# A change to a kernel

A Trainium2 kernel in Tile for eight cores. Each change is traced through the code before it is run; then its result is given, and at the end why.

## The inputs

From the reference program:

~~~python
D_MODEL = 1024
BATCH = 1
SEQ = 512
DEPTH = 2
CHUNK = 64
N_A = DEPTH - DEPTH // 2
N_B = DEPTH // 2
EPS = 1e-6
DN_HEADS = 8
DN_HEAD_DIM = 128
DN_W = DN_HEADS * DN_HEAD_DIM
DN_CONV = 4
SW_Q_HEADS = 16
SW_KV_HEADS = 2
SW_HEAD_DIM = 64
SW_W = SW_Q_HEADS * SW_HEAD_DIM
SW_KV_W = SW_KV_HEADS * SW_HEAD_DIM
WINDOW = 128
WINDOW_CHUNKS = WINDOW // CHUNK
MEM_LEN = 256
MEM_HEADS = 4
MEM_HEAD_DIM = 128
MEM_W = MEM_HEADS * MEM_HEAD_DIM
D_FF = -(-8 * D_MODEL // (3 * 256)) * 256
A_IN = 4 * DN_W + 2 * DN_HEADS + MEM_W
A_OUT = DN_W + MEM_W
B_IN = SW_W + MEM_W
B_OUT = SW_W + MEM_W
kernel_name = 'yoco_gated_deltanet_swa_sink_alibi_memory'
~~~

## The kernel

This version passes the check below. Parts that the changes do not touch are left out, as marked.

~~~python
from concourse import mybir
import concourse.bass as bass
AF = mybir.ActivationFunctionType
ALU = mybir.AluOpType
AX = mybir.AxisListType
BF = mybir.dt.bfloat16
HF = mybir.dt.float16
F32 = mybir.dt.float32
I32 = mybir.dt.int32
ENGINES = {mybir.EngineType.Activation, mybir.EngineType.SP, mybir.EngineType.PE, mybir.EngineType.DVE,
           mybir.EngineType.Pool}
GROUPS = [list(range(8))]
EPS = 1e-6
NL = "natural_log_exp_and_others"
ET_SET = "exp_and_others"
CORES = ("core_a", "core_b", "hbm")
KO = (0, 1, 4, 5, 2, 3, 6, 7)
AG2 = "R p f -> S p R f"
AG3 = "R p k f -> S p k R f"
A2A = "R p S f -> S p R f"
def input_shard_spec():
    return {
        "x": (None, CORES, None),
        "w_mem_kv": (None, None, CORES),
        "w_down": (None, CORES, None),
        "a_A_log": (None, CORES),
        "a_dt_bias": (None, CORES),
    }
def kernel(tc, ins, outs):
    nc = tc.nc
    with tc.sbuf_pool(name="sb", bufs=1) as pool, tc.psum_pool(name="pp", bufs=8) as pp:
        with tc.manual_schedule(engines=ENGINES):
            _body(tc, nc, pool, pp, ins, outs[0])
def _body(tc, nc, pool, pp, ins, out):
    V, S, PE, G, SP = nc.vector, nc.scalar, nc.tensor, nc.gpsimd, nc.sync
    count = [0]
    cur_pool = [pool]
    F5 = ("f5", 4)
    G1 = ("g1", 4)
    TAGS = {"hall": 6, "xall": ("hall", 6), "part": ("hall", 6), "rx": ("hall", 6),
            "w4": 4, "wproj": 4, "wgu": 1, "wdn": 1, "wout": 1,
            "xrow": 2, "hT": 3, "BT": 6, "X": 4, "XT": 4, "Y": 4,
            "junk": 2, "hb": 2, "ffna": 3, "ffnt": F5, "ffnu": F5,
            "bqr": F5, "bqln": F5, "kTt": F5, "qTt": F5, "vTt": F5, "zTt": F5, "kln": F5, "kr": F5, "Gm": F5,
            "dg": F5, "mj": 1, "prob": ("b10", 3), "probn": ("b10", 3), "pT": ("b10", 3),
            "lr": 2, "rz": 2, "so": 2, "ge": 1,
            "kraw": G1, "kg": G1, "ksq": G1, "db": G1, "sqk": G1, "W0": G1, "kst": G1, "ETr": G1, "vst": G1, "wn": G1, "un": G1, "R": G1,
            "mqsq": 1, "mqn": 1, "mqT": 1, "mpe": 1, "mpn": 1, "mpT": 1, "mo": 2}
    MAIN = {"hall", "xall", "part", "rx", "w4", "wproj", "wgu", "wdn", "wout", "xrow", "hT", "junk", "hb",
            "mqsq", "mqn", "mqT", "mpe", "mpn", "mpT", "mo", "mqss", "mqln", "mqrs", "mnm", "msm", "mrc", "ss", "ln", "rs"}
    def sb(shape, dt=BF, name=None, main=False):
        count[0] += 1
        kw = {}
        if name in TAGS:
            v = TAGS[name]
            kw = dict(tag=v[0], bufs=v[1]) if isinstance(v, tuple) else dict(tag=name, bufs=v)
        p = pool if main or name in MAIN else cur_pool[0]
        return p.tile(list(shape), dt, name="%s_%d" % (name or "t", count[0]), **kw)
    def mb(shape, dt=BF, name=None):
        return sb(shape, dt, name, main=True)
    class Scope:
        def __init__(self, name):
            self.cm = tc.sbuf_pool(name=name, bufs=1)
            cur_pool[0] = self.cm.__enter__()
        def close(self):
            self.cm.__exit__(None, None, None)
            cur_pool[0] = pool
    def ps(shape, dt=F32):
        return pp.tile(list(shape), dt, name="bank", tag="bank")
    def act(out_, in_, func, **kw):
        return S.activation(out_, in_, func, **kw)
    def exchange(pieces, kind, pattern, between=None):
        with tc.collective(replica_groups=GROUPS, shared_outs=[o for o, _ in pieces], sems=len(pieces)) as cc:
            incs = []
            for sem, (o, i) in zip(cc.sems, pieces):
                if callable(i):
                    i = i()
                incs.append(cc.remote_dma_broadcast_einops(o, i, remote_sem=sem, **{kind: pattern}))
            if between is not None:
                between()
            for sem, inc, (o, _) in zip(cc.sems, incs, pieces):
                cc.wait_inc(sem, inc, acquire=[o])
    def gate(dst, src):
        G.tensor_copy(dst, src)
    x0 = sb([128, 512], BF, "x0")
    xin = ins["x"][0]
    SP.dma_start(out=x0[0:64, :], in_=xin[:, 0:512])
    S.dma_start(out=x0[64:128, :], in_=xin[:, 512:1024])
    vecA = sb([8, 128], BF, "vecA")
    S.dma_start(out=vecA[:], in_=ins["a_norm"][0].rearrange("(k c) -> k c", c=128))
    S.preload_act_table_set(NL)
    pid_sp = SP.partition_id()
    pid_v = V.partition_id()
    vecs = [sb([40, 128], BF, "vecB"), sb([64, 128], BF, "vecC"), sb([16, 128], BF, "vecD")]
    rows = {}
    r0 = [0, 0, 0]
    def vec(b, key, src, n, eng=SP):
        eng.dma_start(out=vecs[b][r0[b]:r0[b] + n, :], in_=src)
        rows[key] = (b, r0[b])
        r0[b] += n
# ... lines 101 to 107 left out
    def load_proj(w, j):
        SP.dma_start(out=w[:], in_=win[:, :, bass.ds(pid_sp * 128 + j * 1024, 128)])
    mem = sb([128, 2, 1024], BF, "w4")
    SP.dma_start(out=mem[:], in_=ins["mem"][0].rearrange("(t p) d -> p t d", p=128))
# ... lines 112 to 114 left out
    for j in range(3):
        vec(0, "conv%d" % j, ins["a_conv"][0][:, bass.ds(pid_sp * 128 + j * 1024, 128)], 4)
    vec(0, "mk", ins["mem_k_norm"][:, :], 2)
    alog = sb([128, 2], BF, "alog")
# ... lines 119 to 125 left out
    V.tensor_tensor(out=xr[:], in0=ii[:], in1=jj[:], op=ALU.bitwise_xor)
    xrf = mb([128, 128], F32, "xrf")
    V.tensor_copy(xrf[:], xr[:])
    dif = mb([128, 128], F32, "dif")
    V.tensor_tensor(out=dif[:], in0=ii[:], in1=jj[:], op=ALU.subtract)
    pows = mb([128, 2], F32, "pows")
    G.memset(pows[:, 0:1], -0.5)
    G.memset(pows[:, 1:2], 0.5)
    def pool_pow(o, i, e):
        G.tensor_tensor(out=o, in0=i, in1=pows[:, e:e + 1].to_broadcast([128, i.shape[-1]]), op=ALU.pow)
# ... lines 136 to 138 left out
    V.tensor_copy(identb[:], ident32[:])
    identh = mb([128, 128], HF, "identh")
    V.tensor_copy(identh[:], ident32[:])
    pairsum = mb([128, 128], F32, "pairsum")
    V.scalar_tensor_tensor(pairsum[:], xrf[:], 64.0, ident32[:], ALU.is_equal, ALU.add)
    epst = mb([128, 1], F32, "epst")
    V.memset(epst[:], EPS)
    ones128 = mb([128, 128], BF, "ones128")
    V.memset(ones128[:], 1.0 / 128.0)
# ... lines 148 to 150 left out
    G.memset(warmt[:], 0.0)
    def warm(n, cols=512):
        p = ps([128, 512])
        for i in range(n):
            PE.matmul(p[:, 0:cols], lhsT=warmt[:, 0:128], rhs=warmt[:, 0:cols], start=True, stop=True)
    def halves(t):
        return [t[:, 0:256], t[:, 256:512]]
    def row_norm(xs):
        ss = sb([128, 2], F32, "ss")
        for a in range(2):
            junk = sb([128, 256], BF, "junk")
            act(junk[:], xs[a], AF.Square, accum_out=ss[:, a:a + 1])
        p = ps([128, 1])
        for a in range(2):
            PE.matmul(p[:], lhsT=pairsum[:], rhs=ss[:, a:a + 1], start=(a == 0), stop=(a == 1))
        ln = sb([128, 1], F32, "ln")
        act(ln[:], p[:], AF.Ln, scale=1.0 / 1024.0, bias=epst[:])
        rs = sb([128, 1], F32, "rs")
        act(rs[:], ln[:], AF.Exp, scale=-0.5)
        pts = []
        for a in range(2):
            hb = sb([128, 256], HF, "hb")
            V.tensor_scalar(hb[:], xs[a], rs[:], None, ALU.mult)
            pt = ps([128, 2, 128], HF)
            for j in range(2):
                PE.transpose(pt[:, j, :], hb[:, j * 128:(j + 1) * 128], identh[:])
            pts.append(pt)
        return pts
    def add_halves(o, p, x):
        for a in range(2):
            V.tensor_tensor(out=halves(o)[a], in0=halves(p)[a], in1=halves(x)[a], op=ALU.add)
    def kpos(k):
        return (k % 4) // 2 * 4 + k // 4 * 2 + k % 2
    def gain_out(pts, g):
        h = sb([128, 8, 64], HF, "hT")
        gv = g.rearrange("p (h a b) -> p a b h", h=2, a=2)
        for a in range(2):
            V.tensor_tensor(
                out=h[:, a * 4:(a + 1) * 4, :].rearrange("p (h b) q -> p b h q", h=2),
                in0=pts[a][:].rearrange("p b (h q) -> p b h q", h=2),
                in1=gv[:, a].unsqueeze(3).to_broadcast([128, 2, 2, 64]), op=ALU.mult)
        return h
    def gather(h, between=None):
        a = [sb([128, 4, 512], HF, "hall") for _ in range(2)]
        exchange([(a[n][:].rearrange("p k (r f) -> p k r f", r=8), h[:, n * 4:n * 4 + 4, :]) for n in range(2)],
                 "repeat", AG3, between)
        return lambda k: a[kpos(k) // 4][:, kpos(k) % 4, :]
    ones32 = mb([128, 128], F32, "ones32")
    V.memset(ones32[:], 1.0)
# ... lines 200 to 202 left out
    V.tensor_scalar(negm[:], dif[:], 0.0, -1e30, ALU.is_lt, ALU.mult)
    blk64s = mb([128, 128], BF, "blk64s")
    V.tensor_scalar(blk64s[:], xrf[:], 64.0, 1.0 / 64.0, ALU.is_lt, ALU.mult)
    xm = mb([128, 128], F32, "xm")
    V.scalar_tensor_tensor(xm[:], dif[:], 0.0, xrf[:], ALU.is_gt, ALU.mult)
# ... lines 208 to 212 left out
    def level_consts(ls):
        for l in ls:
            ge = sb([128, 128], F32, "ge")
            V.tensor_scalar(ge[:], xm[:], float(2 ** l), None, ALU.is_ge)
            m = mb([128, 128], HF, "lmask")
            V.scalar_tensor_tensor(m[:], xm[:], float(2 ** (l + 1)), ge[:], ALU.is_lt, ALU.mult)
            lmask.append(m)
    level_consts(range(2))
    pva = ps([128, 8], BF)
# ... lines 222 to 226 left out
    def load_cols(b):
        p = ps([128, r0[b]], BF)
        PE.transpose(p[:], vecs[b][0:r0[b], :], identb[0:r0[b], 0:r0[b]])
        vcs[b] = mb([128, r0[b]], F32, "vc")
        V.tensor_copy(vcs[b][:], p[:])
    def col(key, n=1, off=0):
        b, r = rows[key]
        return vcs[b][:, r + off:r + off + n]
    scope = Scope("a")
    load_cols(2)
# ... lines 237 to 244 left out
    for t in range(2):
        mj = sb([128, 1024], BF, "mj")
        act(mj[:], mem[:, t, :], AF.Square, accum_out=mss[:, t:t + 1])
    mln = sb([128, 2], F32, "mln")
    act(mln[:], mss[:], AF.Ln, scale=1.0 / 1024.0, bias=epst[:])
    act(mrs[:], mln[:], AF.Exp, scale=-0.5)
    warm(2)
    def during_gather():
        gate(wk[0:1, 0, 0:1], h0[0:1, 0, 0:1])
        for name in ("k", "q", "v"):
            xp = sb([128, 515], HF, name + "pad")
            G.memset(xp[:, 0:3], 0.0)
            xpads.append(xp)
        for t in range(2):
            pm = ps([128, 8, 128], BF)
# ... lines 260 to 262 left out
        mev = sb([128, 2], F32, "mev")
        V.tensor_scalar(mev[:], mss[:], EPS / 1024.0, EPS * EPS, ALU.mult, ALU.add)
        V.tensor_tensor(out=mevb[:], in0=onesb[:].unsqueeze(1).to_broadcast([128, 2, 128]),
                        in1=mev[:].unsqueeze(2).to_broadcast([128, 2, 128]), op=ALU.mult)
        load_cols(0)
        for k in range(8):
            V.tensor_scalar(wmg[:, 0, k, :], wmem[:, 0, k, :], col("mem_norm0", 1, k), None, ALU.mult)
            act(wmg[:, 1, k, :], wmem[:, 1, k, :], AF.Copy, scale=col("mem_norm1", 1, k))
        pk = ps([128, 2, 256])
        for i in range(2):
            for k in range(8):
                PE.matmul(pk[:, i, :], lhsT=wmg[:, i, k, :], rhs=memT[:, k, :], start=(k == 0), stop=(k == 7))
        for j in (1, 0, 2):
            G.tensor_tensor(
                out=dconv[:, j * 4:(j + 1) * 4, :],
                in0=identb[:].unsqueeze(1).to_broadcast([128, 4, 128]),
                in1=col("conv%d" % j, 4).unsqueeze(2).to_broadcast([128, 4, 128]), op=ALU.mult)
        level_consts(range(2, 7))
        ksq = sb([128, 2, 256], BF, "ksq")
# ... lines 282 to 286 left out
    def mem_keys():
        kraw, kg, ksq = pkh
        pks = ps([128, 2, 256])
        for i in range(2):
            PE.matmul(pks[:, i, :], lhsT=ones128[:], rhs=ksq[:, i, :], start=True, stop=False)
            for t in range(2):
                PE.matmul(pks[:, i, t * 128:(t + 1) * 128], lhsT=mevb[:, t, :], rhs=identb[:], start=False, stop=(t == 1))
        kln = sb([128, 2, 256], F32, "kln")
        act(kln[:], pks[:], AF.Ln)
        kr = sb([128, 2, 256], F32, "kr")
        act(kr[:], kln[:], AF.Exp, scale=-0.5)
        kr_.append(kr)
    def mem_keys2():
        kraw, kg, ksq = pkh
        pv = ps([128, 2, 2, 128], HF)
        for i in range(2):
            for t in range(2):
                PE.transpose(pv[:, i, t, :], kraw[:, i, t * 128:(t + 1) * 128], identh[:])
        for i in range(2):
            act(kg[:, i, :], kraw[:, i, :], AF.Copy, scale=col("mk", 1, i))
        G.tensor_tensor(out=kvsel[:, 0, :, :], in0=kg[:], in1=kr_[0][:], op=ALU.mult)
        return pv
    def mem_values(pv):
        for t in range(2):
            act(kvsel[:, 1, :, t * 128:(t + 1) * 128], pv[:, :, t, :], AF.Copy, scale=mrs[:, t:t + 1])
    def mem_send():
        kvmine = sb([128, 2, 256], HF, "kvmine")
        V.tensor_copy(kvmine[:].unsqueeze(1), kvsel[:, bass.ds(pid_v // 4, 1), :, :])
        exchange([(mkv[:].rearrange("p r i c -> p r (i c)"), kvmine[:].rearrange("p i c -> p (i c)"))], "repeat", AG2,
                 lambda: load_rest(kvmine[0:1, 0, 0:1]))
# ... lines 317 to 336 left out
    sinkb = mb([128, 8], BF, "sinkb")
    for e in range(2):
        SP.dma_start(out=sinkb[e * 64:(e + 1) * 64, :], in_=ins["b_sinks"][:, e * 8:(e + 1) * 8].to_broadcast([64, 8]))
    def load_ffn(i, after=None):
        w = sb([128, 2, 8, 352], BF, "wgu")
        if after is not None:
            gate(w[0:1, 0, 0, 0:1], after)
        src = ins["w_gate_up"][i].rearrange("(k p) n -> p k n", p=128)
        for g in range(2):
            SP.dma_start(out=w[:, g, :, :], in_=src[:, :, bass.ds(pid_sp * 352 + g * 2816, 352)])
        d = sb([128, 3, 1024], BF, "wdn")
        SP.dma_start(out=d[:, 0:2, :], in_=ins["w_down"][i][0:256, :].rearrange("(k p) n -> p k n", p=128))
        SP.dma_start(out=d[0:96, 2, :], in_=ins["w_down"][i][256:352, :])
        return w, d
    wout, ffnw, wqb = [], [], []
    wkv = mb([128, 8, 256], BF, "wkv")
    winb = ins["b_w_in"][0].rearrange("(k p) n -> p k n", p=128)
    def load_rest(after):
        w = sb([128, 12, 1024], BF, "wout")
        wout.append(w)
        gate(w[0:1, 8, 0:1], after)
        src = ins["a_w_out"][0].rearrange("(k p) n -> p k n", p=128)
        for a in (2, 0, 1):
            SP.dma_start(out=w[:, a * 4:(a + 1) * 4, :], in_=src[:, a * 4:(a + 1) * 4, :])
        ffnw.append(load_ffn(0))
        SP.dma_start(out=wkv[:], in_=ins["w_kv"][:, :].rearrange("(k p) n -> p k n", p=128))
        SP.dma_start(out=wmq[1][:], in_=winb[:, :, 1024:1536])
    mkv = mb([128, 8, 2, 256], HF, "mkv")
    def bc4(t):
        return t.unsqueeze(2).to_broadcast([128, 4, 128])
    def c4(t):
        return t.rearrange("p (c i) -> p c i", c=4)
    def rep4(t):
        return t.unsqueeze(1).to_broadcast([128, 4, 128])
    def project(w, p=None, part=(0, 8)):
        p = ps([128, 512]) if p is None else p
        for n in range(*part):
            k = KO[n]
            PE.matmul(p[:], lhsT=w[:, k, :], rhs=hall(k), start=(n == 0), stop=(n == 7))
        return p
    def silu_tanh(p, name):
        t = sb([128, 512], F32, name + "t")
        act(t[:], p[:], AF.Tanh, scale=0.5)
        return t
    def silu2(p, name, t=None):
        t = silu_tanh(p, name) if t is None else t
        o = sb([128, 512], HF, name)
        V.scalar_tensor_tensor(o[:], t[:], 1.0, p[:], ALU.add, ALU.mult)
        return o
    def conv(j, xp, pc=None, taps=(0, 4)):
        pc = ps([128, 512]) if pc is None else pc
        for tap in range(*taps):
            PE.matmul(pc[:], lhsT=dconv[:, j * 4 + tap, :], rhs=xp[:, tap:tap + 512], start=(tap == 0), stop=(tap == 3))
        return pc
# ... lines 391 to 423 left out
    dg = sb([128, 4, 128], F32, "dg")
    V.tensor_tensor(out=dg[:], in0=rep4(ident32[:]), in1=bc4(gc[:]), op=ALU.mult)
# ... lines 426 to 430 left out
    V.tensor_tensor(out=db[:], in0=rep4(identh[:]), in1=bc4(beta[:]), op=ALU.mult)
# ... lines 432 to 441 left out
    def hs(h):
        return slice(h * 256, h * 256 + 256)
    def cs(h):
        return slice(2 * h, 2 * h + 2)
# ... lines 446 to 454 left out
        V.tensor_tensor(out=sqk[:, hs(h)], in0=kT[:, hs(h)], in1=kT[:, hs(h)], op=ALU.mult)
    for h in range(2):
        Gm = sb([128, 2, 128], F32, "Gm")
        V.tensor_tensor(out=Gm[:], in0=pG[:, cs(h), :], in1=negm[:].unsqueeze(1).to_broadcast([128, 2, 128]), op=ALU.add)
# ... lines 459 to 476 left out
    MT = sb([128, 4, 128], HF, "MT")
    def level_mask(l, eng, parts=1):
        b = sb([128, 4, 128], HF, "BT")
        n = 4 // parts
        for a in range(parts):
            eng.tensor_tensor(out=b[:, a * n:(a + 1) * n, :], in0=MT[:, a * n:(a + 1) * n, :],
                              in1=lmask[l][:].unsqueeze(1).to_broadcast([128, n, 128]), op=ALU.mult)
        return b
# ... lines 485 to 487 left out
    for h in range(2):
        for c in (2 * h, 2 * h + 1):
            V.scalar_tensor_tensor(W0[:, c, :], pB[:, c, :], rinv[:, c:c + 1], ETs[h][:, c - 2 * h, :], ALU.mult, ALU.mult)
        V.tensor_tensor(out=MT[:, cs(h), :], in0=pKK[:, cs(h), :], in1=W0[:, cs(h), :], op=ALU.mult)
        V.tensor_tensor(out=B0[:, cs(h), :], in0=MT[:, cs(h), :],
                        in1=lmask[0][:].unsqueeze(1).to_broadcast([128, 2, 128]), op=ALU.mult)
        XT = sb([128, 2, 128], HF, "XT")
        V.tensor_tensor(out=XT[:], in0=identh[:].unsqueeze(1).to_broadcast([128, 2, 128]), in1=B0[:, cs(h), :],
                        op=ALU.subtract)
        XT0.append(XT)
    V.tensor_tensor(out=B1[:], in0=MT[:], in1=rep4(lmask[1][:]), op=ALU.mult)
# ... lines 499 to 504 left out
    qt_ = silu_tanh(pcq, "qT")
    def mem_attention(i, h, result):
        pq = ps([128, 256])
        for k in range(8):
# ... lines 509 to 513 left out
        sq = sb([128, 128], BF, "mqsq")
# ... lines 515 to 517 left out
        ln = sb([128, 2], F32, "mqln")
# ... lines 519 to 527 left out
        V.tensor_tensor(out=qn[:], in0=pq[:].rearrange("p (a d) -> p a d", a=2),
                        in1=rs[:].unsqueeze(2).to_broadcast([128, 2, 128]), op=ALU.mult)
        yield
        pt = ps([128, 2, 128])
# ... lines 532 to 543 left out
        nm = sb([128, 2], F32, "mnm")
        V.tensor_reduce(out=nm[:], in_=psc[:], axis=AX.X, op=ALU.max, negate=True)
# ... lines 546 to 562 left out
        pT = sb([128, 2, 2, 128], HF, "mpT")
        V.tensor_copy(pT[:], ptp[:])
        yield
        po = ps([128, 4, 64])
        for hd in range(4):
            f, a = hd // 2, hd % 2
            for t in range(2):
                PE.matmul(po[:, hd, :], lhsT=mkv[:, 4 + hd, i, t * 128:(t + 1) * 128],
                          rhs=pT[:, a, t, f * 64:(f + 1) * 64], start=(t == 0), stop=(t == 1))
        yield
        mo = sb([128, 4, 64], HF, "mo")
        S.copy(mo[:], po[:])
        result.append(mo)
        yield
    og = sb([128, 512], HF, "og")
    AT = sb([128, 4, 128], HF, "AT")
# ... lines 579 to 591 left out
    ppz = ps([128, 512])
    def pool_scale(o, i, sc, c0, n):
        G.tensor_tensor(out=o[:, c0:c0 + n, :], in0=i[:, c0:c0 + n, :],
                        in1=sc[:, c0:c0 + n].unsqueeze(2).to_broadcast([128, n, 128]), op=ALU.mult)
    def extras():
        qT = sb([128, 512], HF, "qT")
        for h in range(2):
            V.scalar_tensor_tensor(qT[:, hs(h)], qt_[:, hs(h)], 1.0, pcq[:, hs(h)], ALU.add, ALU.mult)
        pcv = ps([128, 512])
        conv(2, xpads[2], pcv, (0, 2))
# ... lines 602 to 609 left out
        for c in range(4):
            PE.transpose(ptk[:, c, :], kT[:, c * 128:(c + 1) * 128], identh[:])
        vT = sb([128, 512], HF, "vT")
        V.scalar_tensor_tensor(vT[:, hs(0)], vt[:, hs(0)], 1.0, pcv[:, hs(0)], ALU.add, ALU.mult)
        yield
        S.copy(kst[:], ptk[:])
        V.scalar_tensor_tensor(vT[:, hs(1)], vt[:, hs(1)], 1.0, pcv[:, hs(1)], ALU.add, ALU.mult)
        pool_pow(nrm[:], ssk[:], 1)
        yield
        ptv = ps([128, 4, 128], HF)
        for c in range(4):
            PE.transpose(ptv[:, c, :], vT[:, c * 128:(c + 1) * 128], identh[:])
        yield
        S.copy(vst[:], ptv[:])
        project(wz, ppz, (0, 3))
        yield
# ... lines 626 to 641 left out
        zT = sb([128, 512], HF, "zT")
        V.scalar_tensor_tensor(zT[:, hs(0)], zt[:, hs(0)], 1.0, ppz[:, hs(0)], ALU.add, ALU.mult)
        for h in range(2):
            G.tensor_tensor(out=rE[:, cs(h)], in0=rinv[:, cs(h)], in1=ETs[h][:, :, 127], op=ALU.mult)
        pool_scale(kd, kst, rE, 0, 3)
        yield
        V.scalar_tensor_tensor(zT[:, hs(1)], zt[:, hs(1)], 1.0, ppz[:, hs(1)], ALU.add, ALU.mult)
        G.tensor_tensor(out=qd[:, 1:4, :], in0=c4(qT[:])[:, 1:4, :], in1=expG[:, 1:4, :], op=ALU.mult)
        yield
        for h in range(2):
            V.tensor_tensor(out=AT[:, cs(h), :], in0=pQK[:, cs(h), :], in1=ETr[:, cs(h), :], op=ALU.mult)
            yield
        act(sqq[:], qT[:], AF.Square, scale=128e-6 ** 0.5)
        yield
        V.tensor_scalar(zs[:], zT[:], col("on"), 0.5, ALU.mult, ALU.mult)
        yield
    def delta():
        cur = []
        for h in range(2):
            pX = ps([128, 2, 128], HF)
            for c in range(2):
                PE.transpose(pX[:, c, :], XT0[h][:, c, :], identh[:])
            X = sb([128, 2, 128], HF, "X")
            if h:
                V.tensor_copy(X[:], pX[:])
            else:
                S.copy(X[:], pX[:])
            cur.append((X, XT0[h]))
        mem_send()
        masks[4] = level_mask(4, G)
# ... lines 672 to 674 left out
        for l in range(1, 7):
# ... lines 676 to 681 left out
            for h in range(2):
                Y = sb([128, 2, 128], HF, "Y")
                S.mul(Y[:], pY[:, cs(h), :], -1.0)
                Ys.append(Y)
            if l == 6:
                S.preload_act_table_set(NL)
            if l < 6:
                for h in range(2):
                    p = ps([128, 2, 128])
                    if l > 3:
                        PE.matmul(p[:], lhsT=identh[:], rhs=bt[:, cs(h), :], start=True, stop=True)
                    PE.matmul(p[:], lhsT=identh[:], rhs=cur[h][0][:], start=True, stop=False)
                    pXs.append(p)
            else:
                warm(1)
            yield
            nxt = []
            if l < 6:
                for h in range(2):
                    for c in range(2):
                        PE.matmul(pXs[h][:, c, :], lhsT=cur[h][1][:, c, :], rhs=Ys[h][:, c, :], start=False, stop=(c == 1))
                for h in range(2):
                    nx = sb([128, 2, 128], HF, "X")
                    S.copy(nx[:], pXs[h][:])
                    nxt.append(nx)
            p = ps([128, 4, 128])
            for h in range(2):
                PE.matmul(p[:, cs(h), :], lhsT=identh[:], rhs=cur[h][1][:], start=True, stop=False)
                for c in range(2):
                    PE.matmul(p[:, 2 * h + c, :], lhsT=Ys[h][:, c, :], rhs=cur[h][1][:, c, :], start=False, stop=(c == 1))
            yield
            xts = []
            for h in range(2):
                nxt_ = sb([128, 2, 128], HF, "XT")
                V.tensor_copy(nxt_[:], p[:, cs(h), :])
                xts.append(nxt_)
            nxt = list(zip(nxt or [None, None], xts))
            yield
            cur = nxt
        TT = [cur[c // 2][1][:, c % 2, :] for c in range(4)]
        warm(1)
        pw, pu = ps([128, 4, 128]), ps([128, 4, 128])
        for c in range(4):
# ... lines 725 to 727 left out
        un = sb([128, 4, 128], HF, "un")
        S.copy(un[:], pu[:])
        wn = sb([128, 4, 128], HF, "wn")
        V.tensor_copy(wn[:, 1:4, :], pw[:, 1:4, :])
        warm(1)
        yield
        pQ, pR = ps([128, 2, 128]), ps([128, 4, 128])
# ... lines 735 to 740 left out
        st = [None] + [sb([128, 128], HF, "st%d" % c) for c in range(1, 4)]
        S.copy(st[1][:], pSs[0][:])
        Qs = []
        for c in (1, 2):
            Q = sb([128, 128], HF, "Q%d" % c)
            V.scalar_tensor_tensor(Q[:], identh[:], expG[:, c, 127:128], pQ[:, c - 1, :], ALU.mult, ALU.add)
            Qs.append(Q)
        PE.matmul(pR[:, 1:4, :], lhsT=identh[:], rhs=qd[:, 1:4, :], start=True, stop=False)
        for c in range(1, 4):
            PE.matmul(pR[:, c, :], lhsT=wn[:, c, :], rhs=AT[:, c, :], start=False, stop=(c == 3))
        R = sb([128, 4, 128], HF, "R")
        S.copy(R[:, 1:4, :], pR[:, 1:4, :])
        PE.matmul(pOs[0][:, 0, :], lhsT=un[:, 0, :], rhs=AT[:, 0, :], start=True, stop=True)
        PE.matmul(pOs[0][:, 1, :], lhsT=un[:, 1, :], rhs=AT[:, 1, :], start=True, stop=False)
        PE.matmul(pSs[1][:], lhsT=Qs[0][:], rhs=st[1][:], start=False, stop=True)
        V.tensor_copy(st[2][:], pSs[1][:])
        PE.matmul(pOs[0][:, 1, :], lhsT=st[1][:], rhs=R[:, 1, :], start=False, stop=True)
        yield
        sos, ozs, prs = [], [], []
        def square(h):
            so = sb([128, 256], BF, "so")
            act(so[:], pOs[h][:], AF.Square)
            oz = sb([128, 256], F32, "rz")
            V.tensor_tensor(out=oz[:], in0=pOs[h][:].rearrange("p c i -> p (c i)"), in1=zs[:, hs(h)], op=ALU.mult)
            sos.append(so)
            ozs.append(oz)
        PE.matmul(pSs[2][:], lhsT=Qs[1][:], rhs=st[2][:], start=False, stop=True)
        V.tensor_copy(st[3][:], pSs[2][:])
        square(0)
        for c in (2, 3):
            PE.matmul(pOs[1][:, c - 2, :], lhsT=un[:, c, :], rhs=AT[:, c, :], start=True, stop=False)
            PE.matmul(pOs[1][:, c - 2, :], lhsT=st[c][:], rhs=R[:, c, :], start=False, stop=True)
        square(1)
        yield
        ogs = []
        for h in range(2):
            pr = ps([128, 256])
            PE.matmul(pr[:], lhsT=onesb[:], rhs=sqq[:, hs(h)], start=True, stop=False)
            PE.matmul(pr[:], lhsT=ones128[:], rhs=sos[h][:], start=False, stop=True)
            prs.append(pr)
        for h in range(2):
            lr = sb([128, 256], F32, "lr")
            act(lr[:], prs[h][:], AF.Ln, bias=eps2[:])
            act(lr[:], lr[:], AF.Exp, scale=-0.5)
            V.tensor_tensor(out=og[:, hs(h)], in0=ozs[h][:], in1=lr[:], op=ALU.mult)
        yield
    po0s = []
    def out_part(i, p, src, ks, first, last):
        for n, k in enumerate(ks):
            for f in range(2):
                PE.matmul(p[f * 64:(f + 1) * 64, :], lhsT=src(k), rhs=wout[i][:, k, f * 512:(f + 1) * 512],
                          start=(first and n == 0), stop=(last and n == len(ks) - 1))
    mo = []
    def mem_out():
        po0s.append(ps([128, 512]))
        out_part(0, po0s[0], lambda k: mo[0][:, k - 8, :], range(8, 12), True, False)
        warm(2)
    ex, ms = extras(), mem_attention(0, h0, mo)
    for n, _ in enumerate(delta()):
        next(ex, None)
        if n >= 1:
            next(ms, None)
    for _ in ms:
        pass
    oall = mb([128, 8, 64], HF, "oall")
    exchange([(oall[:], og[:].rearrange("p (s f) -> p s f", s=8))], "rearrange", A2A, mem_out)
    scope.close()
    scope = Scope("b")
    def ffn(i, hall, xs, outs_):
        wgu, wdn = ffnw[i]
        a = []
        for m in range(3):
            n = 128 if m < 2 else 96
            pg_, pu_ = ps([128, 512]), ps([128, 512])
            for kk in (KO[:4], KO[4:]):
                for g, p in ((0, pg_), (1, pu_)):
                    for k in kk:
                        PE.matmul(p[0:n, :], lhsT=wgu[:, g, k, m * 128:m * 128 + n], rhs=hall(k),
                                  start=(k == KO[0]), stop=(k == KO[7]))
            t = sb([128, 512], F32, "ffnt")
            act(t[0:n, :], pg_[0:n, :], AF.Tanh, scale=0.5)
            u = sb([128, 512], F32, "ffnu")
            V.scalar_tensor_tensor(u[0:n, :], t[0:n, :], 1.0, pg_[0:n, :], ALU.add, ALU.mult)
            av = sb([128, 512], HF, "ffna")
            V.scalar_tensor_tensor(av[0:n, :], u[0:n, :], 0.5, pu_[0:n, :], ALU.mult, ALU.mult)
            a.append(av)
        S.preload_act_table_set(NL)
        def down(j):
            def emit():
                part = sb([128, 8, 256], HF, "part")
                for s2 in range(4):
                    p = ps([128, 2, 256])
                    for s in range(2):
                        for m in range(3):
                            n = 128 if m < 2 else 96
                            for f in range(2):
                                c0 = f * 512 + j * 256
                                tok = (s2 * 2 + s) * 64
                                PE.matmul(p[f * 64:(f + 1) * 64, s, :], lhsT=a[m][0:n, tok:tok + 64],
                                          rhs=wdn[0:n, m, c0:c0 + 256], start=(m == 0), stop=(m == 2))
                    if s2 % 2:
                        S.copy(part[:, s2 * 2:s2 * 2 + 2, :], p[:])
                    else:
                        V.tensor_copy(part[:, s2 * 2:s2 * 2 + 2, :], p[:])
                return part[:]
            return emit
        rx = [sb([128, 8, 256], HF, "rx") for _ in range(2)]
        exchange([(rx[j][:], down(j)) for j in range(2)], "rearrange", A2A)
        for j in range(2):
            p = ps([128, 256])
            for r in range(8):
                PE.matmul(p[:], lhsT=identh[:], rhs=rx[j][:, r, :], start=(r == 0), stop=(r == 7))
            V.tensor_tensor(out=outs_[j], in0=p[:], in1=xs[:, j * 256:(j + 1) * 256], op=ALU.add)
        return rx
    po0 = po0s[0]
    out_part(0, po0, lambda k: oall[:, k, :], range(8), False, True)
    x1 = sb([128, 512], F32, "xrow")
    add_halves(x1, po0, x0)
    h1 = gain_out(row_norm(halves(x1)), col("ffn_norm0", 8))
    S.preload_act_table_set(ET_SET)
    hall1 = gather(h1, lambda: warm(9))
    w1 = sb([128, 12, 1024], BF, "wout")
    wout.append(w1)
    gate(w1[0:1, 0, 0:1], hall1(7)[0:1, 0:1])
    for e in range(2):
        SP.dma_start(out=w1[e * 64:(e + 1) * 64, 0:8, :],
                     in_=ins["b_w_out"][0][e * 512:(e + 1) * 512, :].rearrange("(t d) n -> d t n", d=64))
    SP.dma_start(out=w1[:, 8:12, :], in_=ins["b_w_out"][0][1024:1536, :].rearrange("(k p) n -> p k n", p=128))
    for a in range(4):
        w = sb([128, 2, 1024], BF, "w4")
        SP.dma_start(out=w[:], in_=winb[:, a * 2:a * 2 + 2, 0:1024])
        wqb.append(w)
    alib = sb([128, 8, 128], F32, "alib")
    di = sb([128, 128], I32, "di")
    G.iota(di[:], pattern=[[-1, 128]], base=64, channel_multiplier=1)
    df = sb([128, 128], F32, "df")
    V.tensor_copy(df[:], di[:])
    V.tensor_scalar(df[64:128, :], df[64:128, :], -64.0, None, ALU.add)
    V.scalar_tensor_tensor(df[:], df[:], -1.0, df[:], ALU.mult, ALU.min)
    for t in range(8):
        V.tensor_scalar(alib[0:64, t, :], df[0:64, :], 2.0 ** (-(t + 1) / 2.0), None, ALU.mult)
        V.tensor_scalar(alib[64:128, t, :], df[64:128, :], 2.0 ** (-(t + 9) / 2.0), None, ALU.mult)
    val = sb([128, 8], F32, "val")
    G.memset(val[:], 0.0)
    G.memset(val[:, 0:1], -1e30)
    vcol = sb([128, 1], F32, "vcol")
    V.tensor_copy(vcol[:], val[:, bass.ds(pid_v, 1)])
    V.tensor_scalar(alib[:, :, 0:64], alib[:, :, 0:64], vcol[:], None, ALU.add)
    sink = sb([128, 8], F32, "sink")
    V.tensor_copy(sink[:], sinkb[:])
    kvall = sb([128, 9, 192], HF, "kvall")
    G.memset(kvall[:, 0, :], 0.0)
    kng = sb([128, 1], F32, "kng")
    V.tensor_copy(kng[:], col("kn"))
    bqg = sb([128, 1], F32, "bqg")
    V.tensor_scalar(bqg[:], col("bq"), 64.0 ** -0.5, None, ALU.mult)
    x2 = sb([128, 512], F32, "xrow")
    rx = ffn(0, hall1, x1, halves(x2))
    ffnw.append(load_ffn(1, after=rx[1][0:1, 0, 0:1]))
    pt2 = row_norm(halves(x2))
    hk = gain_out(pt2, col("kv_norm", 8))
    hb_ = gain_out(pt2, col("b_norm", 8))
    pkT = ps([128, 64])
    for k in range(8):
        PE.matmul(pkT[:], lhsT=wkv[:, k, 0:128], rhs=hk[:, kpos(k), :], start=(k == 0), stop=(k == 7))
    pvv = ps([128, 128])
    for k in range(8):
        for f in range(2):
            PE.matmul(pvv[f * 64:(f + 1) * 64, :], lhsT=hk[:, kpos(k), :], rhs=wkv[:, k, 128:256], start=(k == 0), stop=(k == 7))
    def head_norm(p, n, g, name, dst):
        sq = sb([128, n], BF, name + "sq")
        act(sq[:], p, AF.Square)
        yield
        q = ps([128, n])
        PE.matmul(q[:], lhsT=blk64s[:], rhs=sq[:], start=True, stop=True)
        ln = sb([128, n], F32, name + "ln")
        act(ln[:], q[:], AF.Ln, bias=epst[:])
        r = sb([128, n], F32, name + "r")
        act(r[:], ln[:], AF.Exp, scale=-0.5)
        V.scalar_tensor_tensor(dst, p, g[:], r[:], ALU.mult, ALU.mult)
        yield
    def q_proj(a):
        p = ps([128, 4, 64])
        for t in range(4):
            for k in range(8):
                for e in range(2):
                    c0 = e * 512 + (a * 4 + t) * 64
                    PE.matmul(p[e * 64:(e + 1) * 64, t, :], lhsT=wqb[k // 2][:, k % 2, c0:c0 + 64],
                              rhs=hb_[:, kpos(k), :], start=(k == 0), stop=(k == 7))
        return p[:].rearrange("p t q -> p (t q)")
    qb = sb([128, 8, 64], HF, "qb")
    kvm = sb([128, 192], HF, "kvm")
    kcat = sb([128, 128], HF, "kcat")
    vcat = sb([128, 128], HF, "vcat")
    nk = head_norm(pkT[:], 64, kng, "kn", kvm[:, 0:64])
    next(nk)
    S.copy(kvm[:, 64:192], pvv[:])
    pqa = q_proj(0)
    next(nk)
    n0 = head_norm(pqa, 256, bqg, "bq0", qb[:, 0:4, :].rearrange("p t q -> p (t q)"))
    next(n0)
    pqb = q_proj(1)
    next(n0)
    n1 = head_norm(pqb, 256, bqg, "bq1", qb[:, 4:8, :].rearrange("p t q -> p (t q)"))
    next(n1)
    exchange([(kvall[:, 1:9, :], kvm[:])], "repeat", AG2)
    mo2 = []
    ma = mem_attention(1, hb_, mo2)
    for _ in range(4):
        next(ma)
    next(n1)
    for _ in range(5):
        next(ma)
    V.tensor_copy(kcat[:, 64:128], kvm[:, 0:64])
    V.tensor_copy(vcat[64:128, :], kvm[64:128, 64:192])
    V.tensor_copy(kcat[:, 0:64].unsqueeze(1), kvall[:, bass.ds(pid_v, 1), 0:64])
    V.tensor_copy(vcat[0:64, :].unsqueeze(1), kvall[0:64, bass.ds(pid_v, 1), 64:192])
    obs = []
    def sliding():
        sc = sb([128, 8, 128], F32, "sc")
        mx = sb([128, 8], F32, "mx")
        nmx = sb([128, 8], F32, "nmx")
        pr_ = sb([128, 8, 128], HF, "prob")
        den = sb([128, 8], F32, "den")
        es = sb([128, 8], F32, "es")
        rd = sb([128, 8], F32, "rd")
        prn = sb([128, 8, 128], HF, "probn")
        pT = sb([128, 8, 128], HF, "pT")
        pa = []
        for a in range(2):
            p = ps([128, 4, 128])
            for t in range(4):
                for e in range(2):
                    PE.matmul(p[e * 64:(e + 1) * 64, t, :], lhsT=qb[e * 64:(e + 1) * 64, a * 4 + t, :],
                              rhs=kcat[e * 64:(e + 1) * 64, :], start=True, stop=True)
            pa.append(p)
        yield
        for a in range(2):
            r = slice(a * 4, a * 4 + 4)
            V.tensor_tensor(out=sc[:, r, :], in0=pa[a][:], in1=alib[:, r, :], op=ALU.add)
            V.tensor_reduce(out=mx[:, r], in_=sc[:, r, :], axis=AX.X, op=ALU.max)
            V.tensor_tensor(out=mx[:, r], in0=mx[:, r], in1=sink[:, r], op=ALU.max)
            V.tensor_scalar(nmx[:, r], mx[:, r], -1.0, None, ALU.mult)
            V.tensor_tensor(out=es[:, r], in0=sink[:, r], in1=mx[:, r], op=ALU.subtract)
            for t in range(a * 4, a * 4 + 4):
                act(pr_[:, t, :], sc[:, t, :], AF.Exp, bias=nmx[:, t:t + 1], accum_out=den[:, t:t + 1])
            act(es[:, r], es[:, r], AF.Exp)
            yield
        for a in range(2):
            r = slice(a * 4, a * 4 + 4)
            V.tensor_tensor(out=den[:, r], in0=den[:, r], in1=es[:, r], op=ALU.add)
            V.reciprocal(rd[:, r], den[:, r])
            V.tensor_tensor(out=prn[:, r, :], in0=pr_[:, r, :], in1=bc4(rd[:, r]), op=ALU.mult)
            ppt = ps([128, 4, 128], HF)
            for t in range(4):
                PE.transpose(ppt[:, t, :], prn[:, a * 4 + t, :], identh[:])
            if a:
                S.copy(pT[:, r, :], ppt[:])
            else:
                V.tensor_copy(pT[:, r, :], ppt[:])
            yield
        po = ps([128, 8, 64])
        for e in range(2):
            PE.matmul(po[e * 64:(e + 1) * 64, :, :], lhsT=vcat[:, e * 64:(e + 1) * 64],
                      rhs=pT[:, :, e * 64:(e + 1) * 64], start=True, stop=True)
        ob = sb([128, 8, 64], HF, "ob")
        V.tensor_copy(ob[:], po[:])
        obs.append(ob)
    sl = sliding()
    next(sl)
    next(ma)
    next(sl)
    for _ in range(2):
        next(ma)
    next(sl)
    for _ in ma:
        pass
    po1 = ps([128, 512])
    next(sl)
    out_part(1, po1, lambda k: mo2[0][:, k - 8, :], range(8, 12), True, False)
    for _ in sl:
        pass
    out_part(1, po1, lambda k: obs[0][:, k, :], range(8), False, True)
    x3 = sb([128, 512], F32, "xrow")
    add_halves(x3, po1, x2)
    h3 = gain_out(row_norm(halves(x3)), col("ffn_norm1", 8))
    S.preload_act_table_set(ET_SET)
    hall3 = gather(h3, lambda: warm(9))
    xo = [sb([128, 256], BF, "xo%d" % j) for j in range(2)]
    ffn(1, hall3, x3, [t[:] for t in xo])
    xall = [sb([128, 8, 256], BF, "xall") for _ in range(2)]
    exchange([(xall[j][:], xo[j][:]) for j in range(2)], "repeat", AG2)
    ov = out[0].rearrange("(r q) (h j c) -> j h q r c", r=8, h=2, j=2)
    for j in range(2):
        SP.dma_start(out=ov[j][0], in_=xall[j][0:64, :, :])
        S.dma_start(out=ov[j][1], in_=xall[j][64:128, :, :])
    scope.close()
~~~

## The check

Each version is built for the chip and then run in the instruction-level simulator with its race detector on. The run must end, and the outputs must be finite and agree with the reference within bounds. A version can fail by a data race, a semaphore race, a deadlock, NaN or inf, wrong values, a read of memory that it has not written, or a refusal by the build. The simulator fills memory that was never written with NaN and refuses most reads of bytes that still belong to an earlier tile. Tile gives a tile its slot at its first write; tiles of one tag take their slots in the order in which the code first writes them, while other ready work may be reordered; a deadlock over slots is found when the kernel is built. The race detector takes semaphore waits and drains, with what follows from them, as order. Queue order serves between TensorE's matmuls and transposes, except in the row-tile case below; on another engine it does not order a compute instruction's write after an earlier compute instruction's read, whatever the distance. It also counts as data races, when nothing orders them, two engines on one PSUM bank and 32-partition quadrant, reads included; two matmuls from different row tiles of one tiling mode into one bank and quadrant; and two Pool instructions in which different Q7 cores both read or both write the same 16 partitions, the cores being counted from each operand's start partition. A wait on an engine's compute instruction covers its earlier compute instructions. Most reads of SBUF or PSUM bytes last written under another tensor's name are refused, padding included.

## Change 1, to the kernel above

~~~diff
--- before.py
+++ after.py
@@ -42,7 +42,7 @@
             "xrow": 2, "hT": 3, "BT": 6, "X": 4, "XT": 4, "Y": 4,
             "junk": 2, "hb": 2, "ffna": 3, "ffnt": F5, "ffnu": F5,
             "bqr": F5, "bqln": F5, "kTt": F5, "qTt": F5, "vTt": F5, "zTt": F5, "kln": F5, "kr": F5, "Gm": F5,
-            "dg": F5, "mj": 1, "prob": ("b10", 3), "probn": ("b10", 3), "pT": ("b10", 3),
+            "dg": F5, "mj": 1,
             "lr": 2, "rz": 2, "so": 2, "ge": 1,
             "kraw": G1, "kg": G1, "ksq": G1, "db": G1, "sqk": G1, "W0": G1, "kst": G1, "ETr": G1, "vst": G1, "wn": G1, "un": G1, "R": G1,
             "mqsq": 1, "mqn": 1, "mqT": 1, "mpe": 1, "mpn": 1, "mpT": 1, "mo": 2}
@@ -794,7 +794,7 @@
     def mem_out():
         po0s.append(ps([128, 512]))
         out_part(0, po0s[0], lambda k: mo[0][:, k - 8, :], range(8, 12), True, False)
-        warm(2)
+        warm(4)
     ex, ms = extras(), mem_attention(0, h0, mo)
     for n, _ in enumerate(delta()):
         next(ex, None)
@@ -886,141 +886,138 @@
     vcol = sb([128, 1], F32, "vcol")
     V.tensor_copy(vcol[:], val[:, bass.ds(pid_v, 1)])
     V.tensor_scalar(alib[:, :, 0:64], alib[:, :, 0:64], vcol[:], None, ALU.add)
-    sink = sb([128, 8], F32, "sink")
-    V.tensor_copy(sink[:], sinkb[:])
-    kvall = sb([128, 9, 192], HF, "kvall")
+    scs = [sb([128, 4, 129], F32, "sc%d" % a) for a in range(2)]
+    for a in range(2):
+        V.tensor_copy(scs[a][:, :, 128:129], sinkb[:, a * 4:(a + 1) * 4].unsqueeze(2))
+    kvall = sb([128, 9, 256], HF, "kvall")
     G.memset(kvall[:, 0, :], 0.0)
     kng = sb([128, 1], F32, "kng")
-    V.tensor_copy(kng[:], col("kn"))
-    bqg = sb([128, 1], F32, "bqg")
-    V.tensor_scalar(bqg[:], col("bq"), 64.0 ** -0.5, None, ALU.mult)
+    V.tensor_scalar(kng[:], col("kn"), col("bq"), 64.0 ** -0.5, ALU.mult, ALU.mult)
     x2 = sb([128, 512], F32, "xrow")
     rx = ffn(0, hall1, x1, halves(x2))
     ffnw.append(load_ffn(1, after=rx[1][0:1, 0, 0:1]))
     pt2 = row_norm(halves(x2))
     hk = gain_out(pt2, col("kv_norm", 8))
     hb_ = gain_out(pt2, col("b_norm", 8))
-    pkT = ps([128, 64])
+    mo2 = []
+    ma = mem_attention(1, hb_, mo2)
+    def mem_steps(n):
+        for _ in range(n):
+            next(ma, None)
+    pkT = ps([128, 2, 64])
     for k in range(8):
-        PE.matmul(pkT[:], lhsT=wkv[:, k, 0:128], rhs=hk[:, kpos(k), :], start=(k == 0), stop=(k == 7))
+        PE.matmul(pkT[:, 0, :], lhsT=wkv[:, k, 0:128], rhs=hk[:, kpos(k), :], start=(k == 0), stop=(k == 7))
+    for k in range(8):
+        for e in range(2):
+            PE.matmul(pkT[e * 64:(e + 1) * 64, 1, :], lhsT=wkv[:, k, (1 - e) * 64:(2 - e) * 64], rhs=hk[:, kpos(k), :],
+                      start=(k == 0), stop=(k == 7))
+    ksq_ = sb([128, 128], BF, "ksqb")
+    act(ksq_[:], pkT[:].rearrange("p a q -> p (a q)"), AF.Square)
     pvv = ps([128, 128])
     for k in range(8):
         for f in range(2):
             PE.matmul(pvv[f * 64:(f + 1) * 64, :], lhsT=hk[:, kpos(k), :], rhs=wkv[:, k, 128:256], start=(k == 0), stop=(k == 7))
-    def head_norm(p, n, g, name, dst):
-        sq = sb([128, n], BF, name + "sq")
-        act(sq[:], p, AF.Square)
-        yield
-        q = ps([128, n])
-        PE.matmul(q[:], lhsT=blk64s[:], rhs=sq[:], start=True, stop=True)
-        ln = sb([128, n], F32, name + "ln")
-        act(ln[:], q[:], AF.Ln, bias=epst[:])
-        r = sb([128, n], F32, name + "r")
-        act(r[:], ln[:], AF.Exp, scale=-0.5)
-        V.scalar_tensor_tensor(dst, p, g[:], r[:], ALU.mult, ALU.mult)
-        yield
-    def q_proj(a):
-        p = ps([128, 4, 64])
-        for t in range(4):
-            for k in range(8):
-                for e in range(2):
-                    c0 = e * 512 + (a * 4 + t) * 64
-                    PE.matmul(p[e * 64:(e + 1) * 64, t, :], lhsT=wqb[k // 2][:, k % 2, c0:c0 + 64],
-                              rhs=hb_[:, kpos(k), :], start=(k == 0), stop=(k == 7))
-        return p[:].rearrange("p t q -> p (t q)")
-    qb = sb([128, 8, 64], HF, "qb")
-    kvm = sb([128, 192], HF, "kvm")
-    kcat = sb([128, 128], HF, "kcat")
+    pks_ = ps([128, 128])
+    PE.matmul(pks_[:], lhsT=blk64s[:], rhs=ksq_[:], start=True, stop=True)
+    kvm = sb([128, 256], HF, "kvm")
+    kln_ = sb([128, 128], F32, "knln")
+    act(kln_[:], pks_[:], AF.Ln, bias=epst[:])
+    act(kln_[:], kln_[:], AF.Exp, scale=-0.5)
+    V.tensor_copy(kvm[:, 128:256], pvv[:])
+    V.scalar_tensor_tensor(kvm[:, 0:128], pkT[:].rearrange("p a q -> p (a q)"), kng[:], kln_[:], ALU.mult, ALU.mult)
+    exchange([(kvall[:, 1:9, :], kvm[:])], "repeat", AG2)
+    pq = ps([128, 512])
+    for k in range(8):
+        for f in range(2):
+            PE.matmul(pq[f * 64:(f + 1) * 64, :], lhsT=hb_[:, kpos(k), :],
+                      rhs=wqb[k // 2][:, k % 2, f * 512:(f + 1) * 512], start=(k == 0), stop=(k == 7))
+    qraw, qTs, sqs = [], [], []
+    ss8 = sb([128, 8], F32, "ss8")
+    for a in range(2):
+        q = sb([128, 256], HF, "qraw%d" % a)
+        if a:
+            V.tensor_copy(q[:], pq[:, 256:512])
+        else:
+            S.copy(q[:], pq[:, 0:256])
+        qraw.append(q)
+    mem_steps(4)
+    for a in range(2):
+        sq = sb([128, 4, 64], F32, "qsq%d" % a)
+        act(sq[:], pq[:, a * 256:(a + 1) * 256].rearrange("p (t d) -> p t d", t=4), AF.Square)
+        sqs.append(sq)
+    for a in range(2):
+        pt = ps([128, 2, 128], HF)
+        for u in range(2):
+            PE.transpose(pt[:, u, :], qraw[a][:, u * 128:(u + 1) * 128], identh[:])
+        t = sb([128, 2, 128], HF, "bqT%d" % a)
+        V.tensor_copy(t[:], pt[:])
+        qTs.append(t)
+    for a in range(2):
+        V.tensor_reduce(out=ss8[:, a * 4:(a + 1) * 4], in_=sqs[a][:], axis=AX.X, op=ALU.add)
+    act(ss8[:], ss8[:], AF.Ln, scale=1.0 / 64.0, bias=epst[:])
+    rs8 = sb([128, 8], F32, "rs8")
+    act(rs8[:], ss8[:], AF.Exp, scale=-0.5)
+    kcat = sb([128, 2, 128], HF, "kcat")
     vcat = sb([128, 128], HF, "vcat")
-    nk = head_norm(pkT[:], 64, kng, "kn", kvm[:, 0:64])
-    next(nk)
-    S.copy(kvm[:, 64:192], pvv[:])
-    pqa = q_proj(0)
-    next(nk)
-    n0 = head_norm(pqa, 256, bqg, "bq0", qb[:, 0:4, :].rearrange("p t q -> p (t q)"))
-    next(n0)
-    pqb = q_proj(1)
-    next(n0)
-    n1 = head_norm(pqb, 256, bqg, "bq1", qb[:, 4:8, :].rearrange("p t q -> p (t q)"))
-    next(n1)
-    exchange([(kvall[:, 1:9, :], kvm[:])], "repeat", AG2)
-    mo2 = []
-    ma = mem_attention(1, hb_, mo2)
-    for _ in range(4):
-        next(ma)
-    next(n1)
-    for _ in range(5):
-        next(ma)
-    V.tensor_copy(kcat[:, 64:128], kvm[:, 0:64])
-    V.tensor_copy(vcat[64:128, :], kvm[64:128, 64:192])
-    V.tensor_copy(kcat[:, 0:64].unsqueeze(1), kvall[:, bass.ds(pid_v, 1), 0:64])
-    V.tensor_copy(vcat[0:64, :].unsqueeze(1), kvall[0:64, bass.ds(pid_v, 1), 64:192])
-    obs = []
-    def sliding():
-        sc = sb([128, 8, 128], F32, "sc")
-        mx = sb([128, 8], F32, "mx")
-        nmx = sb([128, 8], F32, "nmx")
-        pr_ = sb([128, 8, 128], HF, "prob")
-        den = sb([128, 8], F32, "den")
-        es = sb([128, 8], F32, "es")
-        rd = sb([128, 8], F32, "rd")
-        prn = sb([128, 8, 128], HF, "probn")
-        pT = sb([128, 8, 128], HF, "pT")
-        pa = []
-        for a in range(2):
-            p = ps([128, 4, 128])
-            for t in range(4):
-                for e in range(2):
-                    PE.matmul(p[e * 64:(e + 1) * 64, t, :], lhsT=qb[e * 64:(e + 1) * 64, a * 4 + t, :],
-                              rhs=kcat[e * 64:(e + 1) * 64, :], start=True, stop=True)
-            pa.append(p)
-        yield
-        for a in range(2):
-            r = slice(a * 4, a * 4 + 4)
-            V.tensor_tensor(out=sc[:, r, :], in0=pa[a][:], in1=alib[:, r, :], op=ALU.add)
-            V.tensor_reduce(out=mx[:, r], in_=sc[:, r, :], axis=AX.X, op=ALU.max)
-            V.tensor_tensor(out=mx[:, r], in0=mx[:, r], in1=sink[:, r], op=ALU.max)
-            V.tensor_scalar(nmx[:, r], mx[:, r], -1.0, None, ALU.mult)
-            V.tensor_tensor(out=es[:, r], in0=sink[:, r], in1=mx[:, r], op=ALU.subtract)
-            for t in range(a * 4, a * 4 + 4):
-                act(pr_[:, t, :], sc[:, t, :], AF.Exp, bias=nmx[:, t:t + 1], accum_out=den[:, t:t + 1])
-            act(es[:, r], es[:, r], AF.Exp)
-            yield
-        for a in range(2):
-            r = slice(a * 4, a * 4 + 4)
-            V.tensor_tensor(out=den[:, r], in0=den[:, r], in1=es[:, r], op=ALU.add)
-            V.reciprocal(rd[:, r], den[:, r])
-            V.tensor_tensor(out=prn[:, r, :], in0=pr_[:, r, :], in1=bc4(rd[:, r]), op=ALU.mult)
-            ppt = ps([128, 4, 128], HF)
-            for t in range(4):
-                PE.transpose(ppt[:, t, :], prn[:, a * 4 + t, :], identh[:])
-            if a:
-                S.copy(pT[:, r, :], ppt[:])
-            else:
-                V.tensor_copy(pT[:, r, :], ppt[:])
-            yield
-        po = ps([128, 8, 64])
+    V.tensor_copy(kcat[:, :, 64:128], kvm[:, 0:128].rearrange("p (a q) -> p a q", a=2))
+    V.tensor_copy(vcat[64:128, :], kvm[64:128, 128:256])
+    V.tensor_copy(kcat[:, :, 0:64].unsqueeze(1),
+                  kvall[:, bass.ds(pid_v, 1), 0:128].rearrange("p r (a q) -> p r a q", a=2))
+    V.tensor_copy(vcat[0:64, :].unsqueeze(1), kvall[0:64, bass.ds(pid_v, 1), 128:256])
+    pas = []
+    for a in range(2):
+        p = ps([128, 4, 128])
+        for i in range(4):
+            par = i % 2
+            for e in range(2):
+                PE.matmul(p[e * 64:(e + 1) * 64, i, :],
+                          lhsT=qTs[a][par * 64:(par + 1) * 64, i // 2, e * 64:(e + 1) * 64],
+                          rhs=kcat[par * 64:(par + 1) * 64, int(e != par), :], start=True, stop=True)
+        pas.append(p)
+    mem_steps(1)
+    prs_, dens, nms = [], [], []
+    for a in range(2):
+        nm = sb([128, 4], F32, "nmx%d" % a)
+        for i in range(4):
+            t = 4 * a + i
+            V.scalar_tensor_tensor(scs[a][:, i, 0:128], pas[a][:, i, :], rs8[:, t:t + 1], alib[:, t, :], ALU.mult, ALU.add)
+        V.tensor_reduce(out=nm[:], in_=scs[a][:], axis=AX.X, op=ALU.max, negate=True)
+        pr_ = sb([128, 4, 129], HF, "prob%d" % a)
+        den = sb([128, 4], F32, "den%d" % a)
+        for i in range(4):
+            act(pr_[:, i, :], scs[a][:, i, :], AF.Exp, bias=nm[:, i:i + 1], accum_out=den[:, i:i + 1])
+        prs_.append(pr_)
+        dens.append(den)
+        mem_steps(1 + 2 * a)
+    pTs, obs = [], []
+    po1 = ps([128, 512])
+    for a in range(2):
+        rd = sb([128, 4], F32, "rd%d" % a)
+        V.reciprocal(rd[:], dens[a][:])
+        prn = sb([128, 4, 128], HF, "probn%d" % a)
+        for i in range(4):
+            V.tensor_scalar(prn[:, i, :], prs_[a][:, i, 0:128], rd[:, i:i + 1], None, ALU.mult)
+        ppt = ps([128, 4, 128], HF)
+        for i in range(4):
+            PE.transpose(ppt[:, i, :], prn[:, i, :], identh[:])
+        pT = sb([128, 4, 128], HF, "pTb%d" % a)
+        S.copy(pT[:], ppt[:])
+        pTs.append(pT)
+        mem_steps(2)
+    mem_steps(20)
+    out_part(1, po1, lambda k: mo2[0][:, k - 8, :], range(8, 12), True, False)
+    for a in range(2):
+        po = ps([128, 4, 64])
         for e in range(2):
             PE.matmul(po[e * 64:(e + 1) * 64, :, :], lhsT=vcat[:, e * 64:(e + 1) * 64],
-                      rhs=pT[:, :, e * 64:(e + 1) * 64], start=True, stop=True)
-        ob = sb([128, 8, 64], HF, "ob")
-        V.tensor_copy(ob[:], po[:])
+                      rhs=pTs[a][:, :, e * 64:(e + 1) * 64], start=True, stop=True)
+        ob = sb([128, 4, 64], HF, "ob%d" % a)
+        if a:
+            S.copy(ob[:], po[:])
+        else:
+            V.tensor_copy(ob[:], po[:])
         obs.append(ob)
-    sl = sliding()
-    next(sl)
-    next(ma)
-    next(sl)
-    for _ in range(2):
-        next(ma)
-    next(sl)
-    for _ in ma:
-        pass
-    po1 = ps([128, 512])
-    next(sl)
-    out_part(1, po1, lambda k: mo2[0][:, k - 8, :], range(8, 12), True, False)
-    for _ in sl:
-        pass
-    out_part(1, po1, lambda k: obs[0][:, k, :], range(8), False, True)
+    out_part(1, po1, lambda k: obs[k // 4][:, k % 4, :], range(8), False, True)
     x3 = sb([128, 512], F32, "xrow")
     add_halves(x3, po1, x2)
     h3 = gain_out(row_norm(halves(x3)), col("ffn_norm1", 8))
~~~

### Trace

1. The diff, hunk by hunk.
 - `TAGS`: "prob", "probn" and "pT" lose the shared tag "b10" with 3 slots.
 - `mem_out`: `warm(2)` becomes `warm(4)`; one bank, two more matmuls.
 - Setup: `sink` goes; `scs[a]` [128, 4, 129] F32 holds the sink in column 128. `kvall` widens from 192 to 256 columns. `kng` folds in the q gain, and `bqg` goes.
 - Keys: `pkT` [128, 2, 64], block 1 holding the two KV heads swapped; `ksq_`, `pks_`, `kln_`; `kvm` is [128, 256]; the exchange moves ahead of the query work.
 - Queries: `pq` [128, 512] is token-major, then `qraw`, `sqs`, `ss8`, `rs8`, and transposes into `qTs`.
 - Scores: `kcat` [128, 2, 128]; `pas` two banks; operands chosen by `par` and `e`.
 - Softmax, transpose and output: per-half tiles `prob`, `den`, `probn`, `pTb`, `ob`; memory attention stepped by `mem_steps`.

2. Tags. Names absent from `TAGS` get `kw = {}`, and each name carries `count[0]`, so each such tile is its own. The new names ("qraw0", "prob0", "pTb1" and so on) are written once each in the printed lines, so there is no slot reuse that could stall. Space: new scope-b tiles are about 22 KB per partition against roughly 18 KB removed. The pool total cannot be formed because tiles are left out; growth is under 4 KB.

3. `warm(4)`: every matmul has `start=True, stop=True` on one fresh bank, which nothing reads. `warmt` is written by the memset. Nothing follows from it.

4. Sink column. `scs[a][:, :, 128:129]` is written from `sinkb[:, a*4:(a+1)*4].unsqueeze(2)`: shapes [128, 4, 1] on both sides. Columns 0:128 are written later per `i`. The reduce over 129 columns comes after all four `i` writes, so no unwritten column is read. The exponential's `accum_out` then includes exp(sink - max), which is what `es` added before. The arithmetic agrees.

5. `kng`: `V.tensor_scalar(kng[:], col("kn"), col("bq"), 64.0 ** -0.5, ALU.mult, ALU.mult)` takes one [128, 1] fp32 input, one pointer scalar and one immediate, all in SBUF at partition 0. Is folding the query gain into the key valid? The score sums q_d·bq_d·k_d·kn_d, so it is. In the swapped block, partition p holds head 1 - p//64 at the same d. Both gains were used at all 128 partitions for both heads, as per-dimension gains; their loads are partly left out.

6. `pkT`. Block 0 runs k = 0..7 with start at k = 0, ending before block 1 starts. Block 1's `start` clears the bank's written bits on its quadrants, and block 0 no longer accumulates. Within block 1, e = 0 writes partitions 0-63 and e = 1 writes 64-127, so the alternating groups lie in different quadrants. These matmuls contract all 128 partitions, so there is a single row tile. The same holds for `pvv` and `pq`, with `f` for `e`. All lines stay inside one bank: `pq` is 512 fp32.

7. Key norm. `ksq_` is BF, `blk64s` averages 64 partitions, giving each head's mean square for both blocks. Ln with `epst` and Exp at -0.5 give the factor. `kvm[:, 0:128]` and `kvm[:, 128:256]` together cover all 256 columns before `exchange` sends them; `kvall[:, 0, :]` is set to zero over 256 columns by the memset. So no unwritten bytes reach `kcat` or `vcat` on core 0, and its previous-block scores are masked by `vcol`.

8. Query path. In `pq`, partition f*64+q, column t*64+d is head f*8+t. `ss8` sums squares over d, and 1/64 with eps makes the rms factor `rs8[:, t]`, aligned with scores at partition e*64+q, index t. Transposing `qraw[a][:, u*128:(u+1)*128]` puts head offset t = 4a + 2u + par, dimension d on partition par*64+d, with column e*64+q. ACT and DVE both read `pq`, in one bank: `S.copy` of the left half, `V.tensor_copy` of the right half. Tile serializes same-bank accesses of two engines within a tensor, so that pair closes.

9. Score values. For a = 0, e = 0: i = 0 uses `qTs[0][0:64, 0, 0:64]` and `kcat[0:64, 0, :]` (KV head 0). i = 1 uses `qTs[0][64:128, 0, 0:64]` and `kcat[64:128, 1, :]` (swapped block, again KV head 0). For e = 1: i = 0 uses `kcat[0:64, 1, :]` (head 1) and i = 1 uses `kcat[64:128, 0, :]` (head 1). The indices select the right heads.

10. Score banks. Which part of the array does each matmul use? `p = ps([128, 4, 128])` is 2048 bytes of F32 per partition, exactly one bank. The row position follows the operands' start partition, the column position the output's. The eight issues for a = 0 are:
 - i = 0: e = 0 rows 0-63, output 0-63; e = 1 rows 0-63, output 64-127.
 - i = 1: e = 0 rows 64-127, output 0-63; e = 1 rows 64-127, output 64-127.
 - i = 2 repeats i = 0 and i = 3 repeats i = 1, at further columns of the same bank.
So (i = 0, e = 0) and (i = 1, e = 0) both write partitions 0-63 of one bank from row tiles 0 and 64 of the same 64 × 64 mode. Disjoint columns do not help: collisions are per bank and quadrant.

11. Does anything order these two writes? The removed code had `p[e * 64:(e + 1) * 64, t, :]` with `lhsT=qb[e * 64:(e + 1) * 64, ...]`: row tile and output half moved together, so different row tiles hit different quadrants. Now `par` and `e` are independent. Between i = 0 and i = 1 the loop issues only the (i = 0, e = 1) matmul; there is no wait or other engine's instruction. The Trainium skill's PSUM page says different row tiles cannot access one bank at the same time and that software must synchronize them; measured, such writes into one bank and quadrant raise the collision error. Tile gives two TensorE instructions queue order only, and the check excludes that across row tiles. The later bank (a = 1) repeats the pattern.

12. The rest. `mem_steps` uses `next(ma, None)`, so extra steps are harmless; its body is partly left out. `prn` reads `prs_[a][:, i, 0:128]`, written by Exp. The value product contracts 128 keys from `vcat` and writes each `e` half once. `obs[k // 4][:, k % 4, :]` gives head t = k at the expected rows. `po1`'s first write is the memory part with `first=True`, and the heads finish it. No bank cycle appears: `pkT` and `pks_` are released by the key norm, and `pas` by the score additions.

13. Weighing. Values, shapes and writes trace correctly. The one fault is in the `pas` loop: matmuls from row tiles 0 and 64 write the same bank and quadrants with only queue order between them. It occurs on every schedule, at the first score bank. The forecast is a data race reported there.

Verdict before the run: it fails with a data race (chance of passing: 5 in 100).

### Result

The version failed with a data race.

~~~text
concourse.bass_interp.WorkerRaceCondition: Worker process crashed during simulation: 2 (exit code 1), 6 (exit code 1), 7 (exit code 1), 8 (exit code 1)
Worker 2 raised bass_rust.PsumBankConflict: PSUM bank conflict (core 1): PE WRITE(bank_1508) and the earlier PE WRITE(bank_1508) both use PSUM bank 5, partitions 0-31, and nothing orders them: the earlier instruction is PE instruction #1206 and engine PE is only synchronized with PE instructions through #1204. PSUM collision: two Tensor Engine matmuls from different row tiles (stationary operands at SBUF partitions 0 and 64, tiling mode 64x64) write the same PSUM bank quadrant (partitions 0-63 and 0-63) without ordering. The PE array runs different row tiles of one tiling mode concurrently; on [cut]
Prior Instruction I-1509 :  PE Matmult wait:S[DVE_88]>=183 out=[dt.float32@bank_1508_set:[[512, 64], [1, 128]]] in=[dt.float16@kcat_273_1502_set:[[256, 64], [1, 128]], dt.float16@bqT0_270_1490_set:[[256, 64], [1, 64]]] start_tensor_calc=True stop_tensor_calc=True tile_size=(64, 64) tile_position=(0, 0) ldweights=False  layer=timed_kernel
Current Instruction I-1511 :  PE Matmult out=[dt.float32@bank_1508_set+128:[[512, 64], [1, 128]]] in=[dt.float16@kcat_273_1502_set+16512:[[256, 64], [1, 128]], dt.float16@bqT0_270_1490_set+16384:[[256, 64], [1, 64]]] start_tensor_calc=True stop_tensor_calc=True tile_size=(64, 64) tile_position=(64, 0) ldweights=False  layer=timed_kernel
Prior Instruction Traceback:
File "kernel.py", line 33, in kernel
_body(tc, nc, pool, pp, ins, outs[0])
File "kernel.py", line 973, in _body
PE.matmul(p[e * 64:(e + 1) * 64, i, :],
~~~

## Trying a fix

Steps 10 and 11 found this fault. I-1509 is (i = 0, e = 0) at tile_position (0, 0); I-1511 is (i = 1, e = 0) at (64, 0), offset 128 of bank_1508, PSUM bank 5. A repair must give each `par` its own bank.

~~~diff
--- before.py
+++ after.py
@@ -965,14 +965,12 @@
                   kvall[:, bass.ds(pid_v, 1), 0:128].rearrange("p r (a q) -> p r a q", a=2))
     V.tensor_copy(vcat[0:64, :].unsqueeze(1), kvall[0:64, bass.ds(pid_v, 1), 128:256])
-    pas = []
+    pas = [ps([128, 4, 128]) for _ in range(2)]
     for a in range(2):
-        p = ps([128, 4, 128])
         for i in range(4):
             par = i % 2
             for e in range(2):
-                PE.matmul(p[e * 64:(e + 1) * 64, i, :],
+                PE.matmul(pas[par][e * 64:(e + 1) * 64, 2 * a + i // 2, :],
                           lhsT=qTs[a][par * 64:(par + 1) * 64, i // 2, e * 64:(e + 1) * 64],
                           rhs=kcat[par * 64:(par + 1) * 64, int(e != par), :], start=True, stop=True)
-        pas.append(p)
     mem_steps(1)
     prs_, dens, nms = [], [], []
@@ -981,5 +979,5 @@
         for i in range(4):
             t = 4 * a + i
-            V.scalar_tensor_tensor(scs[a][:, i, 0:128], pas[a][:, i, :], rs8[:, t:t + 1], alib[:, t, :], ALU.mult, ALU.add)
+            V.scalar_tensor_tensor(scs[a][:, i, 0:128], pas[i % 2][:, 2 * a + i // 2, :], rs8[:, t:t + 1], alib[:, t, :], ALU.mult, ALU.add)
         V.tensor_reduce(out=nm[:], in_=scs[a][:], axis=AX.X, op=ALU.max, negate=True)
         pr_ = sb([128, 4, 129], HF, "prob%d" % a)
~~~

Bank `pas[0]` now receives only row tile 0 and `pas[1]` only row tile 64; inside each, the two `e` halves lie in different quadrants. The slots 2 * a + i // 2 cover 0 to 3 once, and the reads use the same index. The count stays two banks, but both live until the a = 1 additions, across one memory step; eight slots should suffice. A second fault in the later, never reached code is the main risk. Chance of passing: 85 in 100.

The patched version passed the check.

The run confirms the whole patch in the simulator; it was not run on a chip. The patch cures the fault: each score bank has one row tile. It gives up an overlap, as half 0's additions now follow matmuls of half 1 too. "A repair must give each `par` its own bank" is too strong: ordering the row tiles would serve too. "Across one memory step" is false: two `mem_steps(1)` calls stand before the a = 1 additions.

## Why change 1 failed

The rule that decides is on the Trainium skill's PSUM page: different row tiles may not access one bank at the same time, and software has to order them. Disjoint columns do not exempt them. Before the change `e` chose the operand rows and the output half together, so different row tiles wrote different quadrants. A chip is exposed too: that page reports collision errors for two row tiles in one bank and quadrant at four or more fp32 columns per matmul, and these write 128.

The trace in hindsight. The forecast was right, and steps 10 and 11 decided it. Step 2 is false where it says "roughly 18 KB removed": with the `head_norm` tiles and the three "b10" slots counted, the removed tiles come to about 22 KB per partition, as much as the new ones, so there is practically no growth; the patched version has the same tiles as the failing one.

To carry over. When matmuls that contract over fewer than 128 partitions share a bank, tabulate each one's operand start partition against its output quadrant, and check that an index choosing the row tile also chooses a different bank or quadrant, or that a wait orders the row tiles.
